# A change to a kernel

A Trainium2 kernel in raw Bass. Each change is traced through the code before it is run; then its result is given, and at the end why.

## The inputs

From the reference program:

~~~python
D_MODEL = 2048
BATCH = 1
SEQ = 256
DEPTH = 1
N_META = 16
GRID_W = 64
C_HY = 1024
HY_ORDER = 2
HY_EMB = 33
HY_HID = 64
SHORT_K = 3
C_FN = 1024
FN_GROUPS = 4
C_NA = 1024
NA_HEADS = 16
NA_HEAD_DIM = C_NA // NA_HEADS
NA_KH_MAX = 8
NA_KW = 16
NA_QB = 16
NA_KU = 32
N_BRANCH = 3
EPS = 1e-6
NEG_INF = -1e30
SPLIT_SIZES = ((HY_ORDER + 1) * C_HY, C_HY, C_FN, C_FN, 3 * C_NA, C_NA, N_BRANCH * D_MODEL)
N_IN = sum(SPLIT_SIZES)
kernel_name = 'hybrid_hyena_fnet_natten_encoder'
_drawn_inputs = setup_inputs
def setup_inputs(seed: int = 0) -> dict:
    key = jax.random.key(seed)
    ks = jax.random.split(key, 24)
    def nrm(k, shape, std):
        return std * jax.random.normal(k, shape, jnp.float32)
    L = SEQ + N_META
    decay0 = jnp.linspace(math.log(1e-2) / 1.5, math.log(1e-2) / 0.3, C_HY, dtype=jnp.float32)
    return {
        'x': nrm(ks[0], (BATCH, SEQ, D_MODEL), 1.0),
        'meta_tokens': nrm(ks[1], (N_META, D_MODEL), 1.0),
        'norm_g': 1.0 + nrm(ks[2], (DEPTH, D_MODEL), 0.02),
        'w_in': nrm(ks[3], (DEPTH, D_MODEL, N_IN), D_MODEL ** -0.5),
        'hy_conv_w': nrm(ks[4], (DEPTH, SHORT_K, (HY_ORDER + 1) * C_HY), SHORT_K ** -0.5),
        'hy_conv_b': nrm(ks[5], (DEPTH, (HY_ORDER + 1) * C_HY), 0.02),
        'hy_flt_w1': nrm(ks[6], (DEPTH, HY_EMB, HY_HID), HY_EMB ** -0.5),
        'hy_flt_b1': nrm(ks[7], (DEPTH, HY_HID), 0.1),
        'hy_flt_w2': nrm(ks[8], (DEPTH, HY_HID, HY_HID), HY_HID ** -0.5),
        'hy_flt_b2': nrm(ks[9], (DEPTH, HY_HID), 0.1),
        'hy_flt_w3': nrm(ks[10], (DEPTH, HY_HID, HY_HID), HY_HID ** -0.5),
        'hy_flt_b3': nrm(ks[11], (DEPTH, HY_HID), 0.1),
        'hy_flt_w4': nrm(ks[12], (DEPTH, HY_HID, HY_ORDER * 2 * C_HY), 0.5 * L ** -0.5),
        'hy_flt_freq': 1.0 + nrm(ks[13], (DEPTH, HY_HID), 0.1),
        'hy_decay': jnp.broadcast_to(decay0, (DEPTH, HY_ORDER, 2, C_HY)) + nrm(ks[14], (DEPTH, HY_ORDER, 2, C_HY), 0.1),
        'hy_skip': nrm(ks[15], (DEPTH, HY_ORDER, C_HY), 0.5),
        'na_rpb': nrm(ks[16], (DEPTH, NA_HEADS, 2 * NA_KH_MAX - 1, 2 * NA_KW - 1), 0.1),
        'na_meta_bias': nrm(ks[17], (DEPTH, NA_HEADS, N_META), 0.1),
        'w_branch_a': nrm(ks[18], (DEPTH, C_HY, D_MODEL), C_HY ** -0.5),
        'w_branch_b': nrm(ks[19], (DEPTH, C_FN, D_MODEL), C_FN ** -0.5),
        'w_branch_c': nrm(ks[20], (DEPTH, C_NA, D_MODEL), C_NA ** -0.5),
        'w_out': nrm(ks[21], (DEPTH, D_MODEL, D_MODEL), D_MODEL ** -0.5),
        'final_g': 1.0 + nrm(ks[22], (D_MODEL,), 0.02),
    }
def setup_inputs(seed=0):
    import zlib
    import numpy as np
    out = dict(_drawn_inputs(seed))
    spreads = {}
    factors = {'norm_g': 4.802,
     'hy_conv_b': 3.776,
     'na_rpb': 50.936,
     'na_meta_bias': 173.157,
     'final_g': 22.656}
    for name, (base, spread) in spreads.items():
        noise = np.random.default_rng([zlib.crc32(name.encode()), seed]).standard_normal(out[name].shape)
        drawn = base * np.exp(spread * noise) if base else spread * noise
        out[name] = jnp.asarray(drawn.astype(out[name].dtype))
    for name, factor in factors.items():
        out[name] = (out[name] * factor).astype(out[name].dtype)
    return out
~~~

## The kernel

This version passes the check below. Parts that the changes do not touch are left out, as marked.

~~~python
from contextlib import ExitStack
import math
import numpy as np
import concourse.bass as bass
from concourse import mybir
F32 = mybir.dt.float32
F32R = mybir.dt.float32r
ALU = mybir.AluOpType
ACT = mybir.ActivationFunctionType
D = 2048
L = 272
NM = 16
NG = L - NM
# ... lines 14 to 57 left out
    before = 2 + c * NBLK + BLOCK_AT[name] + 1
# ... lines 59 to 134 left out
    seen = (col[None, :] >= cs[:, None]) & (col[None, :] < cs[:, None] + KW)
# ... lines 136 to 138 left out
def build(nc, x, meta, w_stream, filt_in, sym_in, fch_in, ftok_in, net_in, negt_in, mask_in, ident_in, params_in, w4,
          decay, rpb, mbias, final_g, out):
    y_dram = nc.dram_tensor("branch_y", [3, 128, 2 * CH, NG], F32, kind="Internal").ap()
    at = [(nc.sbuf_base + 63) // 64 * 64]
# ... lines 143 to 154 left out
    at[0] = raw_at
# ... lines 156 to 172 left out
    at[0] = w4_at
# ... lines 174 to 188 left out
    pT_lo = place("pT_lo", [128, 2, NG], F32R)
    sco = place("sco", [128, 2, L])
    attn_end = at[0]
    at[0] = attn_at
    sd_hi = place("sd_hi", [128, 2, 2, CC], F32R)
    sd_lo = place("sd_lo", [128, 2, 2, CC], F32R)
    hm = place("hm", [128, 2, CC])
    at[0] = attn_end
    x1 = place("x1", [128, 2, L])
    x2_at = at[0]
    x2 = place("x2", [128, 2, L])
    x2_end = at[0]
    at[0] = x2_at
    sd = place("sd", [128, 2, CC])
    at[0] = x2_end
    o = place("o", [128, 2, NG])
    ystage = place("ystage", [128, 2, NG])
    fold_at = at[0]
    folded = place("folded", [128, 2, L])
    fold_end = at[0]
    at[0] = fold_at
    v = place("v", [128, 2, L])
    at[0] = fold_end
    xin_at = at[0]
    y_hi = place("y_hi", [128, 3, 2, CC], F32R)
    y_lo = place("y_lo", [128, 2, 2, CC], F32R)
    p2_hi, p2_lo = (a[:, :, :, :].rearrange("p t r n -> p t (r n)")[:, :, 0:2 * FK] for a in (y_hi, y_lo))
    qk_at = at[0]
    q_two = place("q_two", [128, HC, NG], F32R)
    k_hi = place("k_hi", [128, HC, L + NM], F32R)
    k_lo = place("k_lo", [128, HC, L + NM], F32R)
    qk_end = at[0]
    at[0] = qk_at
    fi_hi = place("fi_hi", [128, 2, L], F32R)
    fi_lo = place("fi_lo", [128, 2, L], F32R)
    fi = place("fi", [128, 2, L])
    gate = place("gate", [128, 2, NG])
    at[0] += 128
    envel = place("envel", [128, 2, 2, CC])
    assert at[0] <= qk_end
    at[0] = qk_end
    u = place("u", [128, 2, L])
    prod = place("prod", [128, 3, 2, CC])
    extra = place("extra", [128, 2, CC])
    at[0] = xin_at
    xin = place("xin", [128, 3, D])
    at[0] = attn_at
    net = place("net", [128, 3 * HID + 4 + L])
    mlpw, zt = net[:, 0:3 * HID + 4], net[0:EMB, 3 * HID + 4:]
    red = place("red", [128, 4, HL])
    hid = place("hid", [128, HL])
    assert at[0] <= attn_end
    at[0] = mix_at
    m_hi = place("m_hi", [128, KT, NG], F32R)
    m_lo = place("m_lo", [128, KT, NG], F32R)
    m_end = at[0]
    at[0] = mix_at
    y_raw = place("y_raw", [128, 3, 2 * CH * NG])
    at[0] = m_end
    yb_hi = place("yb_hi", [128, 3, 2 * CH, NG], F32R)
    yb_lo = place("yb_lo", [128, 3, 2 * CH, NG], F32R)
    mgate = place("mgate", [128, 2, 2, WB])
    msum = place("msum", [128, 2, WB])
    mterm = place("mterm", [128, 2, WB])
    xg_hi = place("xg_hi", [128, KT, NG], F32R)
    at[0] = xn_at
    xg_lo = place("xg_lo", [128, KT, NG], F32R)
    at[0] = xn_at
    h = place("h", [128, 2, D])
    fg = place("fg", [128, D])
    at[0] = m_end
    hg = place("hg", [128, 2, D])
    fsq = place("fsq", [128, 2, JW])
    fjunk = place("fjunk", [128, 2, D])
    CW, CB, SK, NGC = 0, 72, 96, 112
    with ExitStack() as ctx:
        ps = ctx.enter_context(nc.psum_tensor("ps", [128, 8, 512], F32))
        def sem(name):
            return ctx.enter_context(nc.semaphore(name))
        w_landed = [sem(f"w_landed{i}") for i in range(4)]
        hi_done = sem("hi_done")
        lo_done = sem("lo_done")
        half_used = sem("half_used")
        out_mm = sem("out_mm")
        mt_mm = sem("mt_mm")
        x_landed = [sem(f"x_landed{i}") for i in range(3)]
# ... lines 275 to 280 stand in the diff
        ident_landed = sem("ident_landed")
        small_landed = sem("small_landed")
        table_landed = {n: sem(f"{n}_landed") for n in ("filt", "sym", "fch", "ftok")}
        mask_landed = sem("mask_landed")
        w4_landed = sem("w4_landed")
        dec_landed = sem("dec_landed")
        hid_hi = sem("hid_hi")
        hid_done = sem("hid_done")
        w4hi_done = sem("w4hi_done")
        w4lo_done = sem("w4lo_done")
        mlp_mm = sem("mlp_mm")
        mlp_red = sem("mlp_red")
        mlp_sin = sem("mlp_sin")
        x_sq = sem("x_sq")
        eps_set = sem("eps_set")
        x_std = sem("x_std")
        x_rstd = sem("x_rstd")
        x_scaled = sem("x_scaled")
        x1_scaled = sem("x1_scaled")
        xt_mm = sem("xt_mm")
        xt_hi = sem("xt_hi")
        xt_lo = sem("xt_lo")
        dec_abs = sem("dec_abs")
        env_done = sem("env_done")
        h4_mm = sem("h4_mm")
        h4_read = sem("h4_read")
        sd_zeroed = sem("sd_zeroed")
        sd_done = sem("sd_done")
        sdhi_done = sem("sdhi_done")
        sdlo_done = sem("sdlo_done")
        kx_mm = sem("kx_mm")
        ky_mm = sem("ky_mm")
        kf_mm = sem("kf_mm")
        kx_evac = sem("kx_evac")
        kf_half = sem("kf_half")
        kf_evac = sem("kf_evac")
        k_done = sem("k_done")
        khi_done = sem("khi_done")
        a_ev = sem("a_ev")
        proj_read = sem("proj_read")
        t_mm = sem("t_mm")
        t_hi = sem("t_hi")
        t_lo = sem("t_lo")
        fwd_mm = sem("fwd_mm")
        fx_half = sem("fx_half")
        y_full = sem("y_full")
        yhi_done = sem("yhi_done")
        ylo_done = sem("ylo_done")
        inv_mm = sem("inv_mm")
        fold_done = sem("fold_done")
        unfolded = sem("unfolded")
        s_mm = sem("s_mm")
        smax_done = sem("smax_done")
        exp_done = sem("exp_done")
        p_done = sem("p_done")
        pt_mm = sem("pt_mm")
        pt_hi = sem("pt_hi")
        pt_lo = sem("pt_lo")
        pv_mm = sem("pv_mm")
        o_half = sem("o_half")
        o_done = sem("o_done")
        fi_done = sem("fi_done")
        fihi_done = sem("fihi_done")
        n1_mm = sem("n1_mm")
        n1_hi = sem("n1_hi")
        n1_lo = sem("n1_lo")
        n2_mm = sem("n2_mm")
        ya_done = sem("ya_done")
        yb_done = sem("yb_done")
        yc_done = sem("yc_done")
        y_written = sem("y_written")
        b_landed = sem("b_landed")
        b_ready = sem("b_ready")
        y_landed = [sem(f"y_landed{i}") for i in range(3)]
        bhi_done = sem("bhi_done")
        blo_done = sem("blo_done")
        gate_done = sem("gate_done")
        br_read = sem("br_read")
        msum_done = sem("msum_done")
        mhi_done = sem("mhi_done")
        mlo_done = sem("mlo_done")
        xg_done = sem("xg_done")
        h_landed = sem("h_landed")
        h_sum = sem("h_sum")
        hg_done = sem("hg_done")
        f_sq = sem("f_sq")
        f_var = sem("f_var")
        f_std = sem("f_std")
        f_rstd = sem("f_rstd")
        f_done = sem("f_done")
        f1_done = sem("f1_done")
        out_written = sem("out_written")
        pool_link = sem("pool_link")
        zeroed = sem("zeroed")
        dve_link = sem("dve_link")
        block = ctx.enter_context(nc.Block())
        SMALL = 10
        @block.sync
        def _(sp):
            sp.dma_start(xin[0:32, 2, :], meta).then_inc(x_landed[2], 16)
            sp.dma_start(xin[:, 0, :], x[0:128, :]).then_inc(x_landed[0], 16)
            sp.dma_start(net[0:HID, :], net_in).then_inc(first_landed, 16)
            sp.dma_start(net[HID:128, 0:3 * HID + 4], net_in[:, 0:3 * HID + 4]).then_inc(first_landed, 16)
            sp.dma_start(xin[:, 1, :], x[128:256, :]).then_inc(x_landed[1], 16)
            sp.dma_start(ident[:, :], ident_in).then_inc(ident_landed, 16)
            sp.dma_start(raw[:, 0, 0:1024], w_stream[0][:, 0:1024]).then_inc(half_landed, 16)
            sp.dma_start(raw[:, 0, 1024:2048], w_stream[0][:, 1024:2048]).then_inc(w_landed[0], 16)
            for w in range(1, 4):
                sp.dma_start(raw[:, w, :], w_stream[w]).then_inc(w_landed[w], 16)
            for w in range(4, NW):
                sp.wait_ge(half_used, 2 * (w - 3))
                sp.dma_start(raw[:, w % 4, :], w_stream[w]).then_inc(w_landed[w % 4], 16)
            sp.wait_ge(f_done, 1)
            sp.dma_start(out[0:128, :], hg[:, 0, :]).then_inc(out_written, 16)
            sp.wait_ge(f_done, 2)
            sp.dma_start(out[128:256, 0:D // 2], hg[:, 1, 0:D // 2]).then_inc(out_written, 16)
# ... lines 397 to 402 stand in the diff
            pool.dma_start(params[:, :], params_in).then_inc(small_landed, 16)
            pool.dma_start(negt[:, :], negt_in).then_inc(small_landed, 16)
            pool.dma_start(mask[:, :], mask_in).then_inc(mask_landed, 16)
            def load_filter(g):
                if g:
                    pool.wait_ge(h4_mm, 3 * g)
                    pool.wait_ge(env_done, 3 * g)
                for rows in (slice(0, HID), slice(HID, 2 * HID)):
                    pool.dma_start(w4s[rows, :, :].rearrange("p d n -> p (d n)"), w4[g]).then_inc(w4_landed, 16)
                pool.dma_start(absd[:, :, :].rearrange("p d n -> p (d n)"),
                               decay[g].partition_broadcast(128)).then_inc(dec_landed, 16)
            for stacked in (sd_rest[0:STACK, :, :].rearrange("p d n -> p (d n)"), uT_hi[0:STACK, 2, :],
                            vT_rest[0:STACK, :], pT_rest[0:STACK, :]):
                nc.gpsimd.memset(stacked.bitcast(F32), 0.0).then_inc(zeroed, 1)
            def load_table(name, table, hi, lo, n):
                pool.dma_start(hi, table[:, 0:n]).then_inc(table_landed[name], 16)
                pool.dma_start(lo, table[:, n:]).then_inc(table_landed[name], 16)
            pool.wait_ge(x_landed[1], 16)
            load_filter(0)
            load_table("fch", fch_in, fch_hi[:, :, :].rearrange("p a n -> p (a n)"),
                       fch_lo[:, :, :].rearrange("p a n -> p (a n)"), 4 * FK)
            load_table("filt", filt_in, filt_hi[:, :], filt_lo[:, :], FWIDE)
            load_table("ftok", ftok_in, ftok_hi[:, :, :].rearrange("p a n -> p (a n)"),
                       ftok_lo[:, :, :].rearrange("p a n -> p (a n)"), 6 * NG)
            load_table("sym", sym_in, sym_hi[:, :], sym_lo[:, :], 8 * L + 10 * NM)
            pool.wait_ge(mask_landed, 16)
            def load_bias_rows(c):
                for s in range(2):
                    src = bass.AP(rpb.tensor, c * (HC * RPB_R * RPB_C) + ((5 - s) * RPB_C + KW - GRID_W),
                                  [[1, GRID_W], [RPB_R * RPB_C, HC], [1, RPB_W]])
                    pool.dma_start(rows_t[64 * s:64 * s + 64, :, :], src).then_inc(b_landed, 16)
                pool.dma_start(meta_t[:, :], mbias[bass.ds(c, 1), :].rearrange("a n -> (a n)").partition_broadcast(128)
                               ).then_inc(b_landed, 16)
            def make_bias(c):
                pool.wait_ge(b_landed, (c + 1) * 48)
                for hh in range(HC):
                    grid = bias_t[:, hh, NM:NM + 6 * GRID_W].rearrange("p (j k) -> p j k", j=6)
                    flat = rows_t[:, hh, :]
                    toeplitz = bass.AP(flat.tensor, flat.offset, [[flat.ap[0][0], 128], [RPB_C, 6], [1, GRID_W]])
                    msk = mask[:, :].rearrange("p (a k) -> p a k", a=1).broadcast_to([128, 6, GRID_W])
                    nc.gpsimd.tensor_tensor(grid, toeplitz, msk, ALU.add)
                for lo in (0, NM + 6 * GRID_W):
                    last = nc.gpsimd.tensor_copy(bias_t[:, :, lo:lo + NM], meta_t[:, :].rearrange("p (h m) -> p h m", h=HC))
                last.then_inc(b_ready, 1)
            def store_y(c, branch, done):
                pool.wait_ge(done, c + 1)
                pool.dma_start(y_dram[branch, :, bass.ds(c * 2, 2), :], ystage[:, :, :]).then_inc(y_written, 16)
            load_bias_rows(0)
            pool.wait_ge(xt_mm, KT)
            nc.gpsimd.memset(y_hi[0:STACK, 2, :, :].rearrange("p r n -> p (r n)").bitcast(F32), 0.0).then_inc(zeroed, 1)
            load_filter(1)
            pool.wait_ge(kx_mm, 1)
            make_bias(0)
            store_y(0, 1, yb_done)
            def load_y(b, written):
                pool.wait_ge(y_written, written)
                pool.dma_start(y_raw[:, PLACE[b], :], y_dram[BRANCHES[b]].rearrange("p k n -> p (k n)")).then_inc(y_landed[b], 16)
            for c in range(LAST):
                pool.wait_ge(b_ready, c + 1)
                load_bias_rows(c + 1)
                load_filter(2 * c + 2)
                pool.wait_ge(w4hi_done, 2 * c + 3)
                nc.gpsimd.tensor_tensor(w4_lo[:, :, :], w4s[:, :, :], w4_hi[:, :, :].bitcast(F32), ALU.subtract).then_inc(w4lo_done, 1)
                store_y(c, 0, ya_done)
                store_y(c, 2, yc_done)
                load_filter(2 * c + 3)
                store_y(c + 1, 1, yb_done)
                pool.wait_ge(smax_done, (c + 1) * HC)
                make_bias(c + 1)
            pool.wait_ge(n2_mm, CH)
            pool.wait_ge(h4_mm, 3 * NG_F)
            load_y(0, 16 * (3 * CH - 2))
            store_y(LAST, 0, ya_done)
            pool.wait_ge(inv_mm, 2 * CH)
            load_y(1, 16 * (3 * CH - 1))
            store_y(LAST, 2, yc_done)
            load_y(2, 16 * 3 * CH)
            pool.wait_ge(half_used, 2 * W3)
            for tt in range(2):
                pool.dma_start(h[:, tt, :], x[128 * tt:128 * tt + 128, :]).then_inc(h_landed, 16)
# ... lines 483 to 491 left out
        def _(pe):
            mm = nc.tensor.matmul
            def three(out_ap, a_hi, a_lo, b_hi, b_lo, first, last, skip=False):
                mm(out_ap, a_hi, b_hi, start=first, stop=False)
                mm(out_ap, a_hi, b_lo, start=False, stop=False)
                return mm(out_ap, a_lo, b_hi, start=False, stop=last)
            def stacked(out_ap, a, b, first, last):
                return mm(out_ap, a, b, start=first, stop=last)
            def mlp_matmul(layer):
# ... lines 501 to 504 left out
                for part in range(2):
                    rows = slice(HID * part, HID * part + HID)
                    if layer == 0:
                        ins = mm(ps[rows, 3, 0:HL], mlpw[0:EMB, 0:HID], zt[:, HL * part:HL * part + HL], start=True, stop=True)
                    else:
                        ins = mm(ps[rows, 3, 0:HL], mlpw[rows, HID * layer:HID * layer + HID], hid[rows, :], start=True, stop=True)
# ... lines 511 to 520 left out
            def make_h4(g, tt):
# ... lines 522 to 534 left out
                mm(out_ap, hid_s[:, p:p + n], w4_hi[:, :, :].rearrange("p d n -> p (d n)"), start=True, stop=False)
                mm(out_ap, hid_s[:, p:p + n], w4_lo[:, :, :].rearrange("p d n -> p (d n)"), start=False,
# ... lines 537 to 553 left out
            def filter_f(g):
                bank = 7
                pe.wait_ge(kx_evac, g + 1)
                for ri in range(2):
                    out_ap, wide_ap = (ps[0:n, bank, CC * ri:CC * ri + CC] for n in (NM, 3 * NM))
                    col, step = 512 + NM * ri, 4 * NM
                    mm(wide_ap, filt_hi[:, col:col + 3 * NM], sd_hi[:, 0, ri, :], start=True, stop=False)
                    mm(out_ap, filt_hi[:, col:col + NM], sd_lo[:, 0, ri, :], start=False, stop=False)
                    stacked(out_ap, filt_hi[0:STACK, FSTACK + col:FSTACK + col + NM], sd_rest[0:STACK, ri, :], False, False)
                    col += step
                    mm(out_ap, filt_hi[:, col:col + NM], sd_lo[:, 1, ri, :], start=False, stop=False)
                    last = mm(wide_ap, filt_hi[:, col:col + 3 * NM], sd_hi[:, 1, ri, :], start=False, stop=True)
# ... lines 566 to 606 left out
                    main, rest = L * ri + fp, (5 + ri) * L + fp
                    three(out_ap, sym_hi[:, main:main + fn], sym_lo[:, main:main + fn], uT_hi[:, ri, :], uT_lo[:, ri, :],
                          True, False)
                    last = stacked(out_ap, sym_hi[0:STACK, rest:rest + fn], uT_hi[0:STACK, 2, :], False, True)
                last.then_inc(fwd_mm, 1)
            def forward_extra():
                for ri in range(2):
                    out_ap, wide_ap = (ps[0:n, 4, CC * ri:CC * ri + CC] for n in (NM, 3 * NM))
                    col, rest = 8 * L + NM * ri, 8 * L + 4 * NM + 3 * NM * ri
                    mm(wide_ap, sym_hi[:, col:col + 3 * NM], uT_hi[:, ri, :], start=True, stop=False)
                    mm(out_ap, sym_hi[:, col:col + NM], uT_lo[:, ri, :], start=False, stop=False)
                    last = stacked(wide_ap, sym_hi[0:STACK, rest:rest + 3 * NM], uT_hi[0:STACK, 2, :], False, True)
                last.then_inc(fwd_mm, 1)
            def inverse():
                for i in range(2):
                    chans = slice(128 * i, 128 * i + 128)
                    even, odd = ps[:, 4 + i, 0:HL], ps[:, 4 + i, L:L + HL]
                    for f in range(2):
                        back = 2 * L + 3 * HL * f
                        mm(ps[:, 4 + i, 0:L], y_hi[:, f, 0, chans], sym_hi[:, back:back + L], start=f == 0, stop=False)
                        mm(even, y_lo[:, f, 0, chans], sym_hi[:, back:back + HL], start=False, stop=False)
                    stacked(even, y_hi[0:STACK, 2, 0, chans], sym_hi[0:STACK, 7 * L:7 * L + HL], False, True)
                    for f in range(2):
                        back, low = 3 * L + 3 * HL * f, 2 * L + HL * f
                        three(odd, y_hi[:, f, 1, chans], y_lo[:, f, 1, chans], sym_hi[:, back:back + HL],
                              sym_lo[:, low:low + HL], f == 0, False)
                    last = stacked(odd, y_hi[0:STACK, 2, 1, chans], sym_hi[0:STACK, 7 * L + HL:8 * L], False, True)
                last.then_inc(inv_mm, 1)
            def scores(hh):
                for a in range(2):
                    ks = slice(NM, NM + L) if a == 0 else slice(0, L)
                    q_both = q_two[:, hh, 128 * a:128 * a + 128]
                    mm(ps[:, 6 + a, 0:L], q_both, k_hi[:, hh, ks], start=True, stop=False)
                    last = mm(ps[:, 6 + a, 0:L], q_both, k_lo[:, hh, ks], start=False, stop=True)
                last.then_inc(s_mm, 1)
            def turn_p():
                for a in range(2):
                    g0 = 0 if a == 0 else NM
                    m0 = NG if a == 0 else 0
                    for kt in range(2):
                        nc.tensor.transpose(ps[:, 6, NG * kt + 128 * a:NG * kt + 128 * a + 128],
                                            sco[:, a, g0 + 128 * kt:g0 + 128 * kt + 128], ident[:, :])
                    last = nc.tensor.transpose(ps[0:NM, 7, 128 * a:128 * a + 128], sco[:, a, m0:m0 + NM], ident[:, :])
                last.then_inc(pt_mm, 1)
            def attend(hh):
                out_ap = ps[:, 7, NG:2 * NG]
                first, second = (v_two[:, HC * t + hh, :] for t in range(2))
                mm(out_ap, first, pT_hi[:, 0, :], start=True, stop=False)
                mm(out_ap, first, pT_lo[:, 0, :], start=False, stop=False)
                mm(ps[0:64, 7, NG:2 * NG], vT_rest[0:STACK, 64 * hh:64 * hh + 64], pT_rest[0:STACK, :], start=False, stop=False)
                mm(out_ap, second, pT_hi[:, 1, :], start=False, stop=False)
                mm(out_ap, second, pT_lo[:, 1, :], start=False, stop=True).then_inc(pv_mm, 1)
            def fnet_channels(t, bank):
                p, n = TOK[t]
                cols = (slice(0, FK + 1), slice(FK - 1, 2 * FK), slice(0, 2 * FK))[t]
                for i in range(2):
                    last = three(ps[0:n, bank, cols], fi_hi[:, i, p:p + n], fi_lo[:, i, p:p + n], fch_hi[:, i, cols],
                                 fch_lo[:, i, cols], i == 0, i == 1)
                last.then_inc(n1_mm, 1)
            def fnet_tokens():
                for i in range(2):
                    out_ap = ps[:, 4, NG * i:NG * i + NG]
                    for ri in range(2):
                        tab = ri * (1 + i)
                        k0 = FK * ri + i
                        three(out_ap, p2_hi[:, ri, k0:k0 + 128], p2_lo[:, ri, k0:k0 + 128], ftok_hi[:, tab, :],
                              ftok_lo[:, tab, :], ri == 0, False)
                        last = stacked(out_ap, p2_hi[0:STACK, 2, k0:k0 + 128], ftok_hi[0:STACK, 3 + tab, :], False, ri == 1)
                last.then_inc(n2_mm, 1)
            def wide_slab(w, pair, a_hi, a_lo, k0, count, p0):
                for kh in range(2):
                    pe.wait_ge(lo_done, 2 * w + kh + 1)
                    for tt in range(2):
                        toks = slice(p0 + 128 * tt, p0 + 128 * tt + 128)
                        for kk in range(2):
                            k = k0 + 2 * kh + kk
                            cols = slice(WB * kk, WB * kk + WB)
                            last = three(ps[:, pair + tt, :], a_hi[:, k, toks], a_lo[:, k, toks], w_hi[:, w % 2, kh, cols],
                                         w_lo[:, w % 4, kh, cols], k == 0, k == count - 1)
                        if tt == 0 and w >= W3 and k == count - 1:
# ... lines 687 to 692 stand in the diff
            pe.wait_ge(x_scaled, 1)
            pe.wait_ge(x1_scaled, 1)
            turn_x(range(4))
            first_slabs()
            proj_half(2, 2, 0, NM, 0)
            pe.wait_ge(mlp_red, 3)
            proj_half(2, 2, 0, NM, 1)
            pe.wait_ge(hid_done, 1)
            make_h4(0, 0)
            make_h4(0, 1)
            proj_half(3, 2, 1, NM, 0)
            make_h4(0, 2)
            proj_half(3, 2, 1, NM, 1)
            pe.wait_ge(proj_read, 1)
            pe.wait_ge(table_landed["fch"], 32)
            fnet_channels(0, 4)
            fnet_channels(1, 5)
            for c in range(CH):
                for t in range(S1):
                    name, _, n = BLOCKS[t // 2]
                    if t % 2 == 0:
                        pe.wait_ge(proj_read, 1 + c * NBLK + t // 2 - (c == LAST and name == "fgate"))
                    if c == LAST and name in ("fin", "fgate"):
                        q = t - 14 if name == "fin" else t - 16
                        wide_slab(slab_of(c, t), PAIR["gate", 0, 0], xn_hi, xn_lo, 4 * q, KT, NM)
                    elif c == 0 and t == 0:
                        proj_half(EARLY, 0, 0, 0, 0)
                        pe.wait_ge(table_landed["filt"], 32)
                        filter_xy(0)
                        proj_half(EARLY, 0, 0, 0, 1)
                    else:
                        proj_slab(slab_of(c, t), 2 * (t // 2 % 2), t % 2, L - n)
                    if t == 0:
                        if c == 0:
                            pe.wait_ge(zeroed, 5)
                            pe.wait_ge(n1_lo, 1)
                            fnet_channels(2, 4)
                        filter_f(2 * c)
                    if t == 1:
                        if c == 0:
                            pe.wait_ge(table_landed["ftok"], 32)
                            pe.wait_ge(n1_lo, 3)
                            fnet_tokens()
                        make_h4(2 * c + 1, 0)
                        make_h4(2 * c + 1, 1)
                    if t == 2:
                        make_h4(2 * c + 1, 2)
                    if t == 4:
                        filter_xy(2 * c + 1)
                    if t == 5:
                        filter_f(2 * c + 1)
                    if t == 3:
                        pe.wait_ge(fold_done, c * 2 + 1)
                        pe.wait_ge(yb_done, c + 1)
                        if c == 0:
                            pe.wait_ge(table_landed["sym"], 32)
                        turn(folded, 4)
                    if t == 4:
                        pe.wait_ge(t_lo, c * 3 + 1)
                        forward(0, 4)
                        forward(1, 5)
                    if t == 5:
                        pe.wait_ge(y_full, c * 6 + 1)
                        forward_extra()
                    if t == 7:
                        pe.wait_ge(proj_read, blocks_read(c, "k"))
                        pe.wait_ge(k_done, 2 * c + 2)
                        pe.wait_ge(kf_evac, 2 * c + 2)
                        scores(0)
                    if t == 8:
                        pe.wait_ge(p_done, c * HC + 1)
                        turn_p()
                        pe.wait_ge(proj_read, blocks_read(c, "v"))
                        pe.wait_ge(y_full, c * 6 + 3)
                        turn(v, 4)
                    if t == 9:
                        pe.wait_ge(pt_lo, c * HC + 1)
                        scores(1)
                        pe.wait_ge(t_lo, c * 3 + 2)
                        pe.wait_ge(ylo_done, c * 6 + 3)
# ... lines 773 to 884 left out
        def _(act):
# ... lines 886 to 894 left out
            def square(t):
                n = TOK[t][1]
                act.wait_ge(x_landed[t], 16)
                if t < 2:
                    act.wait_ge(x_sq, t + 1)
                A(ps[0:n, 4:8, :].rearrange("p a n -> p (a n)"), xin[0:n, t, :], ACT.Square,
                  accum_out=stat[0:n, t:t + 1]).then_inc(x_sq, 1)
            def deviation(t, squares_):
                n = TOK[t][1]
                act.wait_ge(x_sq, squares_)
# ... lines 905 to 1209 left out
        def _(dve):
# ... lines 1211 to 1262 left out
            V.tensor_tensor_reduce(ps[0:NM, 4:8, :].rearrange("p a n -> p (a n)"), xin[0:NM, 2, :], xin[0:NM, 2, :], 1.0, 0.0,
                                   ALU.mult, ALU.add, stat[0:NM, 2:3]).then_inc(x_sq, 1)
# ... lines 1265 to 1544 left out
            for c in range(0, CH):
                for t in range(S1):
# ... lines 1547 to 1584 left out
                    if t in (8, 10, 12):
                        turned(c * HC + (t - 6) // 2, pt_hi, pt_lo, pT_lo[:, :, :], pT_hi[:, :, :], pT_rest, 6, NG, 32)
# ... lines 1587 to 1605 left out
                    if t == 13:
                        crossed(2, 1, straight(c, 2, 1))
                        turned(c * HC + 4, pt_hi, pt_lo, pT_lo[:, :, :], pT_hi[:, :, :], pT_rest, 6, NG, 32)
# ... lines 1609 to 1775 left out
~~~

## The check

Each version is built for the chip and then run in the instruction-level simulator with its race detector on. The run must end, and the outputs must be finite and agree with the reference within bounds. A version can fail by a data race, a semaphore race, a deadlock, NaN or inf, wrong values, a read of memory that it has not written, or a refusal by the build. The simulator fills memory that was never written with NaN and refuses most reads of bytes that still belong to an earlier tile.

## Change 1, to the kernel above

~~~diff
--- before.py
+++ after.py
@@ -275,6 +275,7 @@
         first_landed = sem("first_landed")
         meta_scaled = sem("meta_scaled")
         meta_zeroed = sem("meta_zeroed")
+        spare_set = sem("spare_set")
         half_landed = sem("half_landed")
         later_hi = sem("later_hi")
         later_lo = sem("later_lo")
@@ -397,6 +398,8 @@
             sp.wait_ge(out_written, 48)
         @block.gpsimd
         def _(pool):
+            nc.gpsimd.memset(pT_lo[:, 0, 0:128].bitcast(F32), 1.0).then_inc(spare_set, 1)
+            pool.wait_ge(spare_set, 1)
             for n, rows in enumerate((slice(32, 64), slice(64, 128))):
                 nc.gpsimd.memset(xin[rows, 2, :], 0.0).then_inc(meta_zeroed, 1)
                 pool.wait_ge(meta_zeroed, n + 1)
@@ -687,6 +690,12 @@
                             last.then_inc(out_mm, 1)
                     last.then_inc(half_used, 1)
             mlp_matmul(0)
+            pe.wait_ge(spare_set, 1)
+            pe.wait_ge(x_sq, 3)
+            ones = pT_lo[:, 0:1, 0:128]
+            for n in range(4):
+                mm(ps[:, 2, :].rearrange("p (a n) -> p a n", a=4), ones[:, 0, :], ones.broadcast_to([128, 4, 128]),
+                   start=True, stop=True)
             pe.wait_ge(ident_landed, 16)
             pe.wait_ge(meta_zeroed, 2)
             pe.wait_ge(meta_scaled, 1)
~~~

### Trace

1. Hunks in order.
 - Hunk 1 adds one semaphore, `spare_set`.
 - Hunk 2 puts a GpSimd memset of 1.0 on `pT_lo[:, 0, 0:128]` (512 B in each of 128 partitions) and a Pool wait on `spare_set` at 1, ahead of the `xin` memsets.
 - Hunk 3 adds on PE, after `mlp_matmul(0)`: waits on `spare_set` at 1 and `x_sq` at 3, then four matmuls from `pT_lo` into PSUM bank 2.

2. Who else increments `spare_set`? Only the memset, once. Both waits ask for 1, and nothing clears it. One increment serves two waiters without ambiguity. The visible list holds fewer than the 256 semaphores on the core, of which some are reserved.

3. Can `x_sq` reach 3, and only when all squares are done? The DVE `tensor_tensor_reduce` on row block 2 gives one increment. `square(t)` has `if t < 2: act.wait_ge(x_sq, t + 1)`, so tile 0 waits for 1 and makes 2, and tile 1 waits for 2 and makes 3. The increments form a chain, so 3 has one meaning.

4. Could the PE wait close a cycle? After the hunk, PE already waits for `meta_scaled`, `x_scaled` and `x1_scaled` with no matmul but the four new ones between those waits and `mlp_matmul(0)`. Scaling tile 1 needs its sum of squares, hence the third `x_sq`. So anything ACT or DVE needs to reach 3 was already available from PE before `mlp_matmul(0)` ended. The new wait repeats a dependency. The Pool wait follows a memset that waits on nothing, so `meta_zeroed` is only delayed.

5. Is the memset ordered with other early writers of those bytes? `net`, `red` and `hid` start at `attn_at`, and `net` is filled by an SP DMA at kernel start with no wait on Pool. With HID 64 and L 272, `net` is (192 + 4 + 272)·4 = 1872 B; `red` and `hid`, with HL about 136, add about 2176 and 544, ending near 4.6 KB. `pT_lo` is 2048 B followed by `sco` at 2176 B, so it begins about 4224 B before `attn_end`. The region's length depends on lines left out.

6. A bound is available. `sd_hi`, `sd_lo` and `hm` also start at `attn_at`: with CC 256 they take 4096 + 4096 + 2048 = 10240 B, and `x1` follows at `attn_end`. If they fit, as the layout intends, `pT_lo` starts at or past byte 6016, beyond `hid`. No assert prints this, so some uncertainty stays. `xin` begins after `fold_end`, above the region, so the x DMAs do not touch it.

7. The later overlap is `sd_lo` or `hm` over `pT_lo`. These hold results of the filter net's last layer, which comes from `make_h4` on PE, issued after the four matmuls. The Trainium skill says matmuls start and complete in program order, so any writer gated by `h4_mm` runs after the reads. The lines of those writers are left out; `sd_zeroed` has no printed writer, though `sd` itself lies at `x2_at`. Attention's own writes through `turned` at t == 8 come after `pt_mm`, later still on PE.

8. Is bank 2 free? The squares write `ps[0:n, 4:8, :]`, and the DVE reduce writes banks 4 to 7 too. `mlp_matmul` uses bank 3. Evacuations of bank 2 follow later PE work such as `proj_half(2, 2, ...)`, issued on the same queue. No printed engine access to bank 2 precedes that work. Bits are set over the whole bank, and `three(... first ...)` carries `start=first`, which the Trainium skill says clears the bank's bits, so the 128.0 left there is overwritten.

9. Operand legality. The output is 4·128 = 512 fp32, one bank exactly. Stationary is [128, 128] and moving [128, 4, 128], step 0 on the middle dimension, both F32R. `broadcast_to` on a size-1 middle dimension is the form used for `msk`. The memset through `.bitcast(F32)` into SBUF touches no PSUM, and it initialises all 512 B that are read, ordered by `spare_set`. No unwritten byte is read, and the sums are 128.0, finite.

10. Weighing: the products in bank 2 are never evacuated, and `pT_lo` is rewritten before attention reads it. The riskiest new access is the early memset inside the shared attention region; the size bound from `sd_hi`, `sd_lo` and `hm` places it past `net`, and `spare_set` orders the PE read. No failure follows from the printed lines, so a pass is expected.

Verdict before the run: it passes the check (chance of passing: 86 in 100).

### Result

The version passed the check. It also gave the right result on a Trainium2 chip.

## Why change 1 passed

A near version failed with a data race:

~~~text
RaceCondition: Serialization hazard (Pool instruction with Q7 core 2 writing SBUF partitions 32-47 then Pool instruction with Q7 core 0 writing SBUF partitions 32-47): the earlier instruction is Pool instruction #5 and engine Pool is only synchronized with Pool instructions through #4 when the current instruction issues; two Q7 cores both reading, or both writing, the same 16 SBUF partitions at the same time can corrupt data and hang the Pool engine (seen on trn2 hardware). Make the Pool engine wait for the earlier instruction's completion before it issues the current one.
Earlier instruction:
[cut]
~~~

From that version to this one:

~~~diff
--- before.py
+++ after.py
@@ -400,4 +400,5 @@
         def _(pool):
             nc.gpsimd.memset(pT_lo[:, 0, 0:128].bitcast(F32), 1.0).then_inc(spare_set, 1)
+            pool.wait_ge(spare_set, 1)
             for n, rows in enumerate((slice(32, 64), slice(64, 128))):
                 nc.gpsimd.memset(xin[rows, 2, :], 0.0).then_inc(meta_zeroed, 1)
~~~

The easiest place to break is the first two Pool memsets. The added one writes `pT_lo[:, 0, 0:128]` from partition 0 over 128 partitions, so Q7 core 2 writes partitions 32-47. The next writes `xin[rows, 2, :]` with rows 32 to 63. Cores are counted from the operand's start partition, so there core 0 writes partitions 32-47. The byte ranges differ, but two cores write the same 16 partitions.

`pool.wait_ge(spare_set, 1)` keeps it right: Pool issues the `xin` memset only after the first has completed. The near version lacks exactly this line, and its message names core 2, then core 0, on partitions 32-47, with Pool synchronized only through #4 while the earlier instruction is #5. The rule that one Pool engine must wait here comes from the message; the Trainium skill's GPSIMD page supports the ground for it, that consecutive Pool instructions are not a barrier between Q7 cores. The following `xin` memset, rows 64 to 127, is held by the existing `pool.wait_ge(meta_zeroed, n + 1)`.

On PE, `pe.wait_ge(spare_set, 1)` orders the reads of the ones, and `pe.wait_ge(x_sq, 3)` asks for a count that the printed increments reach. The chip result was right for this version; the near version on a chip is not run.

The trace in hindsight. The outcome was reached without the real cause. Step 4 mentioned the Pool wait only as a delay, and no step asked which Q7 cores two successive memsets use. Step 10 is right that `spare_set` orders the PE read, but it is incomplete: it weighs the early memset only by its addresses and that read, while the risk shown by the near version is Pool against Pool on partitions 32-47, closed by `pool.wait_ge(spare_set, 1)`. The recounted sizes hold: 1872, 2176, 544, 4224, 10240 and 6016 bytes. Step 6's bound assumes that `sd_hi`, `sd_lo` and `hm` fit the region, and step 7 rests on writers left out. The pass reports no race or wrong value from either, but does not print the addresses.

To carry over. When a GpSimd instruction is added, work out which Q7 core writes each 16-partition group from the operand's start partition, in it and its Pool neighbours, and check for a completion wait where two cores meet on one group, even if the bytes differ.
